# A change to a kernel

A Trainium2 kernel in raw Bass. Each change is traced through the code before it is run; then its result is given, and at the end why.

## The inputs

From the reference program:

~~~python
D_MODEL = 1024
BATCH = 1
SEQ = 256
DEPTH = 2
CHUNK = 64
LEFT_CHUNKS = 8
BAND = (LEFT_CHUNKS + 1) * CHUNK
HEAD_DIM = 64
N_HEADS_A = 8
N_HEADS_C = 8
WIDTH_A = N_HEADS_A * HEAD_DIM
WIDTH_C = N_HEADS_C * HEAD_DIM
POOL_WINDOWS = (2, 4, 8, 16)
N_POOL_GROUPS = 4
POOL_GROUP_DIM = 128
WIDTH_B = N_POOL_GROUPS * POOL_GROUP_DIM
REL_CLIP = 128
N_REL = 2 * REL_CLIP + 1
N_BRANCHES = 3
D_FF = 2816
Q_BLOCK = 128
N_MOD = 9
EPS = 1e-6
NEG_INF = -1e30
SPLIT_SIZES = (WIDTH_A, WIDTH_A, WIDTH_A, WIDTH_B, WIDTH_C, WIDTH_C, WIDTH_C, N_HEADS_C, N_BRANCHES * D_MODEL)
D_IN = sum(SPLIT_SIZES)
SPLIT_POINTS = tuple(int(p) for p in np.cumsum(SPLIT_SIZES)[:-1])
HEADS_PER_GROUP = 8
DILATION_GROUPS = ((128, 1), (512, 4), (2048, 16))
N_GROUPS = len(DILATION_GROUPS)
N_ATTN_HEADS = N_GROUPS * HEADS_PER_GROUP
QKV_WIDTH = N_ATTN_HEADS * HEAD_DIM
ATTN_OUT = HEADS_PER_GROUP * HEAD_DIM
CONV_WIDTH = D_MODEL
CONV_K = 3
NUM_BUCKETS = 32
MAX_DISTANCE = 2048
BLOCK = 128
def setup_inputs(seed=0):
    out = dict(first_inputs(seed))
    for name, value in second_inputs(seed + 1).items():
        if name != "x":
            out[name + "_2"] = value
    return out
def setup_inputs(seed=0):
    import zlib
    import numpy as np
    out = dict(_drawn_inputs(seed))
    spreads = {}
    factors = {'qk_gain': 7.405, 'pool_scale': 3.37}
    for name, (base, spread) in spreads.items():
        noise = np.random.default_rng([zlib.crc32(name.encode()), seed]).standard_normal(out[name].shape)
        drawn = base * np.exp(spread * noise) if base else spread * noise
        out[name] = __import__('jax').numpy.asarray(drawn.astype(out[name].dtype))
    for name, factor in factors.items():
        out[name] = (out[name] * factor).astype(out[name].dtype)
    return out
~~~

## The kernel

This version passes the check below. Parts that the changes do not touch are left out, as marked.

~~~python
from contextlib import ExitStack
import numpy as np
import concourse.bass as bass
from concourse import mybir
F32 = mybir.dt.float32
F32R = mybir.dt.float32r
ALU = mybir.AluOpType
ACT = mybir.ActivationFunctionType
AX_X = mybir.AxisListType.X
P = 128
D = 1024
S = 256
# ... lines 13 to 15 left out
HEAD = 64
# ... lines 17 to 29 left out
def ffn_units():
    gate, up, down, n = [], [], [], 0
    for i, parts in enumerate(PARTS):
# ... lines 33 to 66 left out
HEADS = {"a": 16, "b": 8}
TURNS = {"a": 1, "b": 3}
TURN_STEP, VALUE_STEP = {"a": 2, "b": 1}, {"a": 3, "b": 2}
# ... lines 70 to 78 left out
    def __init__(self, sem, per, start=0):
        self.sem, self.start = sem, start
        self.base = [start + sum(per[k] for k in STAGES[:s]) for s in range(len(STAGES) + 1)]
    def at(self, s, k):
        return self.base[s] + k
def build(nc, t, out):
    ctx = ExitStack()
    with ctx:
# ... lines 87 to 93 left out
        proj = sb("proj", [P, 32, S])
# ... lines 95 to 122 left out
        cum_both = nc.alloc_sbuf_tensor_at("cum_both", [P, S], F32R, offset=bias_at + 4 * S)
# ... lines 124 to 130 left out
        pick = sb("pick", [P, 8], F32R)
# ... lines 132 to 144 left out
        proj_f, temp_f, tok_f = flat(proj[:, :, :]), temp[:, :], flat(tok[:, :, :])
        bank = [ps(f"bank{i}", [P, 512]) for i in range(4)]
        acc = ps("acc", [P, 2048])
# ... lines 148 to 152 left out
        def tokens(tt):
            return slice(P * tt, P * tt + P)
# ... lines 155 to 161 left out
        def score_places(kind, m):
            if kind == "b":
                return acc[:, 1024:1408], acc[:, 0:768]
            first = 512 * (m % 2)
            return acc[:, first:first + P], acc[:, first + P:first + 3 * P]
# ... lines 167 to 182 left out
        for s, kind in enumerate(STAGES):
# ... lines 184 to 211 left out
        chain = signal("chain")
# ... lines 213 to 248 left out
        scores_done = signal("scores_done", 0, 32, 16)
        logits_ready = signal("logits_ready", 0, 32, 16)
# ... lines 251 to 336 left out
        for s, kind in enumerate(STAGES):
# ... lines 338 to 341 left out
        for m, item in enumerate(items):
# ... lines 343 to 351 left out
        def _(sp):
# ... lines 353 to 386 left out
            for m, (what, s, k, part) in enumerate(items):
# ... lines 388 to 390 left out
                if what == "unit" and s in (0, 3) and k in (12, 15, 18, 21, 24):
# ... lines 392 to 394 left out
                    sp.dma_start(table_store[first_table:first_table + 4],
                                 tables[first_table:first_table + 4].unsqueeze(1).to_broadcast([4, P, TAB])
# ... lines 397 to 402 left out
        def _(act):
            activate = nc.scalar.activation
            def high(s, k):
# ... lines 406 to 416 left out
                elif s and k < 2:
                    act.wait_ge(scores_done.sem, scores_done.at(s, 0))
# ... lines 419 to 424 left out
            def modulate(s, k):
# ... lines 426 to 428 left out
                dst = gate_all if ada_pairs(s)[p][0] == "gate" else shift_all
                act.wait_ge(ada_used.sem, ada_used.at(s, p + 1))
                activate(dst[:, 512 * (p % 2):512 * (p % 2) + 512], ada_bank(s, p), ACT.Copy
# ... lines 432 to 515 left out
            def evacuate(s, j, tt, table, dst, func=ACT.Copy):
                activate(dst, bank[(BANK_A if STAGES[s] == "a" else BANK_B)[j] + tt][:, :], func
                         ).then_inc(taken.sem, 1)
            def attention(s, copy_gate, gates_from):
                kind, l = STAGES[s], (s // 3) % 2
                wide, turns, count = {"a": P, "b": 3 * P}[kind], TURNS[kind], HEADS[kind]
                def bias_load(i):
                    src = table_groups[i // 4][i % 4] if kind == "b" else table_rows[l * 20 + i]
                    dst = bias_t[:, i % 2, :]
                    dst = dst.rearrange("p (g n) -> p g n", g=3) if kind == "b" else dst[:, 0:S]
                    act.dma_start(dst, src).then_inc(bias_landed[i % 2].sem, 16)
                def out_part(m):
                    act.wait_ge(out_done.sem, out_done.at(s, m + 1))
                    tile, r0 = m // 2, HEAD * (m % 2)
                    activate(y_high[r0:r0 + HEAD, tile, :], small[r0:r0 + HEAD, S:2 * S], ACT.Copy
# ... lines 531 to 534 left out
                for i in range(count + VALUE_STEP[kind]):
# ... lines 536 to 546 left out
                    if i < count:
                        for half, logits in enumerate(logit_places(kind, i)):
                            c = 2 * (i % 2) + half
                            act.wait_ge(logits_ready.sem, logits_ready.at(s, 2 * i + half + 1))
# ... lines 551 to 574 left out
            def mixer_a(s):
# ... lines 576 to 587 left out
                def roots_of_heads(i, tt):
                    act.wait_ge(head_summed.sem, head_summed.at(s, 2 * i + tt + 1))
                    activate(head_root[:, tt, :], head_sq[:, tt, :], ACT.Sqrt, scale=1.0 / HEAD, bias=eps[:, 0:1]
                             ).then_inc(head_rooted.sem, 1)
                def heads_out(i, tt):
# ... lines 593 to 595 left out
                    activate(proj[:, 4 * i:4 * i + 4, tokens(tt)], fours(bank[BANK_A[j] + tt][:, :]), ACT.Copy,
# ... lines 597 to 620 left out
                for k in range(4, G_A):
# ... lines 622 to 656 left out
                    if k == 18:
                        act.wait_ge(cum_done.sem, cum_done.at(s, 2))
                        activate(cum_both[0:104, :], acc[0:104, 0:S], ACT.Copy, scale=-1.0).then_inc(cum_high.sem, 1)
# ... lines 660 to 668 left out
            def mixer_b(s):
# ... lines 670 to 691 left out
                for k in range(4, G_B):
# ... lines 693 to 706 left out
                    if 26 <= k:
                        i = k - 26
                        wait_used(s, k)
                        activate(flat(proj[:, 2 * i:2 * i + 2, :]), bank[i % 4][:, :], ACT.Copy,
                                 scale=HEAD ** -0.5 if i < 6 else 1.0).then_inc(qk_ready.sem, 1)
# ... lines 712 to 727 left out
            for half, dst in enumerate(first_bias):
                act.dma_start(dst, t["bias_ada"][0:1, 1024 * half:1024 * half + 1024]).then_inc(rows_landed.sem, 16)
# ... lines 730 to 737 left out
            for i in range(4):
                g = params[:, QKG + 2 * i:QKG + 2 * i + 1]
                activate(g, g, ACT.Copy, scale=HEAD ** -0.5).then_inc(c_ready.sem, 1)
# ... lines 741 to 751 left out
            for s, kind in enumerate(STAGES):
# ... lines 753 to 761 left out
        def _(dve):
# ... lines 763 to 820 left out
            def norm(s, tt):
# ... lines 822 to 830 left out
                for half in range(2):
                    w = half_of(work, tt, half)
                    c = slice(512 * half, 512 * half + 512)
# ... lines 834 to 840 left out
            def low_of_h(s, tt, half, merged=0):
                dve.wait_ge(h_high_ready.sem, h_high_ready.at(s, merged + 2 * tt + half + 1))
                dst = slice(4 * half, 4 * half + 4)
                tensor(h_low[:, dst, tokens(tt)], fours(bank[tt + 2 * half][:, :]),
                       h_high[:, dst, tokens(tt)].bitcast(F32), ALU.subtract).then_inc(h_ready.sem, 1)
# ... lines 846 to 849 left out
                norm(s, 0)
                first = 2 if s == 12 or STAGES[s] == "f" else 1
                if 0 < s < 12:
                    low(s, first)
                if s < 12:
                    low_of_h(s, 0, 0)
                    low_of_h(s, 0, 1)
                if s:
                    update(s - 1, 1, 0)
                    update(s - 1, 1, 1)
                if s == 0:
                    low(s, 2)
                elif s < 12:
                    low(s, first + 1)
                    if first == 1:
                        low(s, 3)
                norm(s, 1)
                if s == 0:
                    low(s, 3)
            def early(s):
                if s < 11:
                    low(s + 1, 0)
                    if STAGES[s + 1] == "f":
                        low(s + 1, 1)
            def ffn(s):
                def product(n, tt):
                    c = BLOCKS[n]
                    dve.wait_ge(silu_ready.sem, silu_ready.at(s, 2 * n + tt + 1))
                    if tt == 0:
                        dve.wait_ge(part_done.sem, part_done.at(s, 2 * n + 2))
                    else:
                        wait_used(s, UP[n] + PARTS[n] - 1)
                    tensor(hidden_at(tt, c), silu_at(tt, c), bank[2 + tt][:, 0:c], ALU.mult
                           ).then_inc(hidden_ready.sem, 1)
                def low_of_hidden(n, tt):
                    c = BLOCKS[n]
                    dst = slice(4 * (n % 2), 4 * (n % 2) + c // P)
                    dve.wait_ge(hidden_high.sem, hidden_high.at(s, 2 * n + tt + 1))
                    tensor(y_low[:, dst, tokens(tt)], fours(bank[2 + tt][:, 0:c]),
                           y_high[:, dst, tokens(tt)].bitcast(F32), ALU.subtract).then_inc(hidden_split.sem, 1)
                product(0, 0)
                for half in range(2):
                    low_of_h(s, 1, half)
                low(s, 4)
                low(s, 5)
                low_of_hidden(0, 0)
                product(0, 1)
                low(s, 6)
                low(s, 7)
                for n in range(1, LAST + 1):
                    for k in range(GATE[n], DOWN[n - 1] + (PARTS[n - 1] if n < LAST else 0)):
                        if k == GATE[n]:
                            if n > 1:
                                low_of_hidden(n - 1, 0)
                            low_of_hidden(n - 1, 1)
                        if k == DOWN[n - 1] - 1:
                            product(n, 0)
                            product(n, 1)
                        low(s, k + 4)
                        scale_ready(s, k)
                low_of_hidden(LAST, 0)
                low_of_hidden(LAST, 1)
                scale_ready(s, DOWN[LAST - 1] + 1)
                early(s)
            def attention(s, gates_from):
                kind = STAGES[s]
                groups, ago, count, values = {"a": 1, "b": GROUPS2}[kind], TURN_STEP[kind], HEADS[kind], VALUE_STEP[kind]
                grouped = lambda a: a.rearrange("p (g n) -> p g n", g=groups)
                def out_part(m):
                    tile, r0 = m // 2, HEAD * (m % 2)
                    dve.wait_ge(y_high_ready.sem, y_high_ready.at(s, m + 1))
                    tensor(y_low[r0:r0 + HEAD, tile, :], small[r0:r0 + HEAD, S:2 * S],
                           y_high[r0:r0 + HEAD, tile, :].bitcast(F32), ALU.subtract).then_inc(y_ready.sem, 1)
                def logits(m):
                    forget = m >= 8
                    if m >= ago:
                        dve.wait_ge(turned_done.sem, turned_done.at(s, TURNS[kind] * (m - ago + 1)))
                    if not forget:
                        dve.wait_ge(bias_landed[m % 2].sem, bias_landed[m % 2].at(s, 16 * (m // 2 + 1)))
                    if kind == "a" and not forget:
# ... lines 930 to 936 stand in the diff
                                         op0=ALU.add, op1=ALU.add))
                        else:
                            bias = grouped(bias_t[:, m % 2, 0:groups * S])
                            if half == 0:
                                bias = bias[:, :, 128:256]
                            linked(tensor(grouped(logit), grouped(score), bias, ALU.add))
                        nc.vector.tensor_reduce(neg_top[:, c:c + 1], logit, AX_X, ALU.max, negate=True
                                                ).then_inc(logits_ready.sem, 1)
                def normalize(m):
                    for half, logit in enumerate(logit_places(kind, m)):
                        c = 2 * (m % 2) + half
                        dve.wait_ge(exp_ready.sem, exp_ready.at(s, 2 * m + half + 1))
                        linked(nc.vector.reciprocal(share[:, c:c + 1], total[:, c:c + 1]))
                        nc.vector.tensor_scalar(logit, logit, share[:, c:c + 1], None, ALU.mult
                                                ).then_inc(probs_ready.sem, 1)
                for i in range(count + values):
                    if kind == "b" and i >= values:
                        out_part(i - values)
                    if i < count:
                        logits(i)
                    if kind == "a" and 1 <= i <= count:
                        normalize(i - 1)
                    if kind == "a" and i >= values:
                        out_part(i - values)
                    if i % 2 and 3 <= i <= count + 1:
                        low(s, gates_from + (i - 1) // 2 + 3)
                    if kind == "a" and SUM_HEAD <= i < SUM_HEAD + 8:
                        sum_step(s, 5, i - SUM_HEAD)
                    if kind == "b" and i < count:
                        normalize(i)
            def merge(s, tt, half, group, last_unit, gates, first=False, last=False):
                acc_wait(s, 3 * group, last_unit, tt, half)
                w, g = half_of(work, tt, half), gate_at(gates, tt, half)
                if first:
                    tensor(w, acc_at(tt, half), g, ALU.mult).then_inc(acc_taken.sem, 1)
                    return
                part = temp[:, 512 * half:512 * half + 512]
                tensor(part, acc_at(tt, half), g, ALU.mult).then_inc(acc_taken.sem, 1)
                taken_before = 4 * group + 2 * tt + half
                dve.wait_ge(acc_taken.sem, acc_taken.at(s, taken_before + 1))
                add = tensor(w, w, part, ALU.add)
                if last:
                    add.then_inc(normed.sem, 1)
            def mixer_a(s):
                l = (s // 3) % 2
                def heads_in(i):
                    j = QK_A[i]
                    for tt in range(TT):
                        dve.wait_ge(head_squared.sem, head_squared.at(s, 2 * i + tt + 1))
                        nc.vector.tensor_reduce(head_sq[:, tt, :],
                                                temp[:, 512 * tt:512 * tt + 512].rearrange("p (h e) -> p h e", e=HEAD),
                                                AX_X, ALU.add).then_inc(head_summed.sem, 1)
                    for tt in range(TT):
                        dve.wait_ge(head_rooted.sem, head_rooted.at(s, 2 * i + tt + 1))
                        linked(nc.vector.reciprocal(head_rstd[:, tt, :], head_root[:, tt, :]))
                        tensor(hidden_at(tt, 512).rearrange("p (h e) -> p h e", e=HEAD),
                               bank[BANK_A[j] + tt][:, :].rearrange("p (h e) -> p h e", e=HEAD),
                               head_rstd[:, tt, :].unsqueeze(2).to_broadcast([P, 8, HEAD]), ALU.mult
                               ).then_inc(head_normed.sem, 1)
                for half in range(2):
                    low_of_h(s, 1, half)
                for k in range(4):
                    low(s, k + 4)
                for k in range(4, G_A):
                    if k == 5:
                        for g in range(4):
                            dve.wait_ge(pool_d_done.sem, pool_d_done.at(s, 1))
                            nc.vector.tensor_copy(proj[:, 8 + g, :], acc[:, 512 * g:512 * g + S]
                                                  ).then_inc(pool_d_ready.sem, 1)
                    if k == 6:
                        for g in range(4):
                            dve.wait_ge(pool_high.sem, pool_high.at(s, g + 1))
                            fused(out=y_low[:, g, :], in0=acc[:, 512 * g + S:512 * g + 2 * S],
                                  scalar=params[:, POOLS + 4 * l + g:POOLS + 4 * l + g + 1],
                                  in1=y_high[:, g, :].bitcast(F32), op0=ALU.mult, op1=ALU.subtract
                                  ).then_inc(pool_ready.sem, 1)
                    if k == 14:
                        dve.wait_ge(f_done.sem, f_done.at(s, 1))
                        linked(nc.vector.tensor_scalar(f_val, acc[0:8, 0:S], f_bias[:, l:l + 1], None, ALU.add))
                        fused(out=f_abs, in0=f_val, scalar=-1.0, in1=f_val, op0=ALU.mult, op1=ALU.max
# ... lines 1017 to 1022 left out
                    if k == 17:
                        dve.wait_ge(logf_turned.sem, logf_turned.at(s, 1))
                        turned_f = acc[:, S:S + 16].rearrange("p (t h) -> p t h", t=TT)
                        nc.vector.tensor_copy(logf.rearrange("p t (b e) -> p t b e", b=4)[:, :, :, 0:8],
                                              turned_f.unsqueeze(2).to_broadcast([P, TT, 4, 8])
                                              ).then_inc(logf_ready.sem, 1)
                    if k == 19:
# ... lines 1030 to 1032 left out
                        for r in (32, 96):
                            fused(out=cum_both[r:r + 8, :], in0=acc[r:r + 8, 0:S], scalar=-1.0,
                                  in1=cum_both[r:r + 8, :].bitcast(F32), op0=ALU.mult, op1=ALU.subtract
# ... lines 1036 to 1069 left out
            def mixer_b(s):
                l = (s // 3) % 2
                def conv(i):
# ... lines 1073 to 1075 left out
                    for tap in range(3):
                        for a in range(2):
                            d = 2 * i + a
                            dst = temp[:, S * a:S * a + S]
# ... lines 1080 to 1082 left out
                            if tap == 0:
                                ins = nc.vector.tensor_scalar(dst, u, w, None, ALU.mult)
                            else:
                                ins = fused(out=dst, in0=u, scalar=w, in1=dst, op0=ALU.mult, op1=ALU.add)
# ... lines 1087 to 1142 left out
            tensor(pick[:, :], pick_sum, ident[:, 96:104], ALU.add).then_inc(pick_ready.sem, 1)
# ... lines 1144 to 1146 left out
            nc.vector.tensor_copy(probs_t[:, 0:1024].rearrange("p (k n) -> p k n", k=8),
                                  c_act[:, 0, :].unsqueeze(2).to_broadcast([P, 8, P])).then_inc(c_spread.sem, 1)
            first_sum(0, 0)
            dve.wait_ge(table_landed.sem, 80)
            nc.vector.tensor_copy(tok_f[0:16, 0:P - 1], tok_f[0:16, P - 1:P].to_broadcast([16, P - 1])
# ... lines 1152 to 1165 left out
            for s, kind in enumerate(STAGES):
# ... lines 1167 to 1170 left out
        def _(pe):
            mm = nc.tensor.matmul
            def triple(dst, a_h, a_l, b_h, b_l, start):
                mm(dst, a_h, b_h, start=start, stop=False, skip_group_check=True)
                mm(dst, a_h, b_l, start=False, stop=False, skip_group_check=True)
                return mm(dst, a_l, b_h, start=False, stop=True, skip_group_check=True)
# ... lines 1177 to 1180 left out
            def block_unit(s, k, tt, dst, part=0, parts=2, fresh=False, first=0, end=None):
                split = 8 // parts
                wh, wl = weights(s, k, split)
                for kk in range(first, end or split):
# ... lines 1185 to 1187 left out
                    last = triple(dst, h_high[:, tile, tokens(tt)], h_low[:, tile, tokens(tt)],
# ... lines 1189 to 1195 left out
            def channel_unit(s, k, dst):
                wh, wl = weights(s, k, 8)
                for tile in range(8):
                    for i in range(2):
                        c = slice(P * i, P * i + P)
                        last = triple(dst[:, S * i:S * i + S], wh[:, tile, c], wl[:, tile, c],
                                      h_high[:, tile, :], h_low[:, tile, :], tile == 0 and i == 0)
                last.then_inc(used.sem, 1)
            def row_unit(s, k, tt, src, tiles, start=False, last=False, taken_before=None, halves=(0, 1)):
                wh, wl = weights(s, k, 2)
                for half in halves:
                    if taken_before is not None:
                        pe.wait_ge(acc_taken.sem, acc_taken.at(s, taken_before + 2 * tt + half + 1))
                    c = slice(512 * half, 512 * half + 512)
# ... lines 1210 to 1226 left out
            def ada(s, k):
                p = ADA_AT[STAGES[s]].get(k)
                if p is None or p >= len(ada_pairs(s)):
                    return
                pe.wait_ge(ada_part.sem, ada_part.at(s, 8 * (p + 1)))
                pe.wait_ge(mod_ready.sem, mod_ready.at(s, p))
                if STAGES[s] == "f":
                    block_now = max(n for n in range(LAST + 1) if GATE[n] < k)
                    pe.wait_ge(silu_ready.sem, silu_ready.at(s, 2 * block_now + 2))
                mm(ada_bank(s, p), ones, ada_sum[:, :], start=True, stop=True, skip_group_check=True
                   ).then_inc(ada_used.sem, 1)
            def mod_wait(s, p):
                pe.wait_ge(mod_ready.sem, mod_ready.at(s, min(p, len(ada_pairs(s)))))
            def ffn(s):
                def gate(n, tt, part):
                    if n and part == 0:
                        pe.wait_ge(silu_ready.sem, silu_ready.at(s, 2 * (n - 1) + tt + 1))
                        if tt == 1:
                            mod_wait(s, sum(k < GATE[n] for k in ADA_AT["f"]))
                    block_unit(s, GATE[n] + part, tt, bank[tt][:, 0:BLOCKS[n]], part, PARTS[n], n == 0)
                def up(n, tt, part, first=0, end=None):
                    if n and part == 0:
                        pe.wait_ge(hidden_split.sem, hidden_split.at(s, 2 * (n - 1) + tt + 1))
                    block_unit(s, UP[n] + part, tt, bank[2 + tt][:, 0:BLOCKS[n]], part, PARTS[n], False, first, end)
                def turn_hidden(n, tt):
                    pe.wait_ge(hidden_ready.sem, hidden_ready.at(s, 2 * n + tt + 1))
                    src = hidden_at(tt, BLOCKS[n])
                    for j in range(BLOCKS[n] // P):
                        last = nc.tensor.transpose(bank[2 + tt][:, P * j:P * j + P], src[:, P * j:P * j + P], ident)
                    last.then_inc(hidden_turned.sem, 1)
                def down(n, part, tt, halves=(0, 1)):
                    if part == 0:
                        pe.wait_ge(hidden_split.sem, hidden_split.at(s, 2 * n + tt + 1))
                    first = 4 * (n % 2) + 2 * part
                    row_unit(s, DOWN[n] + part, tt, y, (first, first + 1), start=n == 0 and part == 0,
                             last=n == LAST and part == PARTS[n] - 1, halves=halves)
                gate(0, 0, 0)
                gate(0, 0, 1)
                up(0, 0, 0)
                up(0, 0, 1, 0, 2)
                turn_h(s, 1, 0)
                turn_h(s, 1, 1)
                up(0, 0, 1, 2)
                gate(0, 1, 0)
                gate(0, 1, 1)
                turn_hidden(0, 0)
                up(0, 1, 0)
                up(0, 1, 1)
                for n in range(1, LAST + 1):
                    for part in range(PARTS[n]):
                        gate(n, 0, part)
                        if n == 1:
                            turn_hidden(0, 1)
                        gate(n, 1, part)
                    for part in range(PARTS[n]):
                        up(n, 0, part)
                        up(n, 1, part)
                        ada(s, UP[n] + part)
                    if n == LAST:
                        break
                    for part in range(PARTS[n - 1]):
                        for tt in range(TT):
                            down(n - 1, part, tt)
                        ada(s, DOWN[n - 1] + part)
                    turn_hidden(n, 0)
                    turn_hidden(n, 1)
                down(LAST - 1, 0, 0)
                turn_hidden(LAST, 0)
                down(LAST - 1, 1, 0)
                ada(s, DOWN[LAST - 1] + 1)
                turn_hidden(LAST, 1)
                down(LAST, 0, 0)
                down(LAST, 1, 0)
                down(LAST - 1, 0, 1)
                down(LAST - 1, 1, 1)
                down(LAST, 0, 1)
                down(LAST, 1, 1, (0,))
                turn_next(s)
                down(LAST, 1, 1, (1,))
            def attention(s, gate_unit):
# ... lines 1307 to 1330 stand in the diff
                        n = turns * m + part
                        if part < 2:
                            pe.wait_ge(probs_ready.sem, probs_ready.at(s, 2 * m + (part + 1 if kind == "b" else 2)))
                        if n >= 2:
                            pe.wait_ge(turned_ready.sem, turned_ready.at(s, n - 1))
                        for j, g3 in enumerate((part,) if kind == "b" else (0, 1, 2)):
                            for g in range(groups):
                                c = o + (P * g if g3 == 0 else wide + S * g + P * (g3 - 1))
                                d = wide * j + P * g
                                last = nc.tensor.transpose(turned[n % 2][:, d:d + P], temp[:, c:c + P], ident)
                        last.then_inc(turned_done.sem, 1)
                def values(m):
                    o = 576 * (m % 2) if kind == "a" else 0
                    if m:
                        pe.wait_ge(y_ready.sem, y_ready.at(s, m))
                    pe.wait_ge(turned_ready.sem, turned_ready.at(s, turns * (m + 1)))
                    base = 1024 if m >= 8 else 0
                    for half in range(2):
                        parts = [(0, 0)] if half == 0 else [(0, 1), (1, 2)]
                        todo = [(g, kt, g3) for kt, g3 in parts for g in range(groups)]
                        for j, (g, kt, g3) in enumerate(todo):
                            c = (512 * g if kind == "b" else base) + P * (m % 8 // 2)
                            p0 = o + wide * g3 + P * g
                            last = mm(small[:, S + P * half:S + P * half + P], tok[:, kt, c:c + P],
                                      probs_t[:, p0:p0 + P], start=j == 0, stop=j == len(todo) - 1,
                                      skip_group_check=True)
                    last.then_inc(out_done.sem, 1)
                for i in range(count + ago):
                    if kind == "a" and 2 <= i < count + 2:
                        turn(i - 2)
                    if i < count:
                        scores(i)
                    if i >= ago:
                        values(i - ago)
                    if kind == "b" and 1 <= i <= count:
                        turn(i - 1)
                    if i < count:
                        gate_unit(i // 4, i // 2 % 2, i % 2)
            def last_rows(s, first):
                for half in range(2):
                    turn_h(s, 0, half, 4)
                for tt in range(TT):
                    for i in range(4):
                        if tt == 0 and i == 3:
                            for half in range(2):
                                turn_h(s, 1, half, 4)
                        if i % 2 == 0:
                            pe.wait_ge(h_ready.sem, h_ready.at(s, 4 + 2 * tt + i // 2 + 1))
                        for half in range(2):
                            row_unit(s, first + i, tt, h, (2 * i, 2 * i + 1), start=i == 0, last=i == 3,
                                     taken_before=(8 if STAGES[s] == "a" else 4) if i == 0 else None, halves=(half,))
                            if (tt, i, half) == (1, 3, 0):
                                turn_next(s)
            def mixer_a(s):
                def block(j, part, tt, fresh=False, first_row=0, end=None):
                    if part == 0 and j in (6, 7, 8, 9):
                        pe.wait_ge(qk_ready.sem, qk_ready.at(s, 2 * (j - 6) + tt + 1))
                    elif part == 0 and j >= 2:
                        before = {2: 0, 3: 1, 4: 2}.get(j, j - 1)
                        pe.wait_ge(taken.sem, taken.at(s, TAKEN_A.index((before, tt)) + 1))
                    block_unit(s, 2 * j + part, tt, bank[BANK_A[j] + tt][:, :], part, 2, fresh, first_row, end)
                def turn_heads(i):
                    j = QK_A[i]
                    for tt in range(TT):
                        pe.wait_ge(head_normed.sem, head_normed.at(s, 2 * i + tt + 1))
                        src = hidden_at(tt, 512)
                        for q in range(4):
                            last = nc.tensor.transpose(bank[BANK_A[j] + tt][:, P * q:P * q + P],
                                                       src[:, P * q:P * q + P], ident)
                        last.then_inc(head_turned.sem, 1)
                block(0, 0, 0, True)
                block(0, 1, 0, True)
                block(1, 0, 0)
                block(1, 1, 0, False, 0, 2)
                turn_h(s, 1, 0)
                turn_h(s, 1, 1)
                block(1, 1, 0, False, 2)
                block(0, 0, 1, True)
                block(0, 1, 1, True)
                block(1, 0, 1)
                block(1, 1, 1)
                for k in range(4, G_A):
# ... lines 1413 to 1421 left out
                    if k == 5:
# ... lines 1423 to 1425 left out
                        for g in range(4):
                            mm(acc[:, 512 * g:512 * g + S], tok[:, 0, 512 + P * g:512 + P * g + P],
                               proj_f[:, 384 * g:384 * g + S], start=True, stop=False, skip_group_check=True)
                            last = mm(acc[:, 512 * g + P:512 * g + S], tok[:, 1, 512 + P * g:512 + P * g + P],
                                      proj_f[:, 384 * g + S:384 * g + S + P], start=False, stop=True,
                                      skip_group_check=True)
                        last.then_inc(pool_d_done.sem, 1)
                    if k == 6:
                        for g in range(4):
                            pe.wait_ge(pool_d_ready.sem, pool_d_ready.at(s, g + 1))
                            last = mm(acc[:, 512 * g + S:512 * g + 2 * S], proj_f[:, 1536 + P * g:1536 + P * g + P],
                                      proj[:, 8 + g, :], start=True, stop=True, skip_group_check=True)
# ... lines 1438 to 1456 left out
                    if k == 18:
                        pe.wait_ge(logf_ready.sem, logf_ready.at(s, 1))
                        mm(acc[:, S + 32:S + 40], upto[:, 0:P], logf[:, 0, 0:8], start=True, stop=True,
                           skip_group_check=True)
                        mm(acc[:, S + 40:S + 48], upto[:, P:S], logf[:, 0, 0:8], start=True, stop=False,
                           skip_group_check=True)
                        mm(acc[:, S + 40:S + 48], upto[:, 0:P], logf[:, 1, 0:8], start=False, stop=True,
                           skip_group_check=True).then_inc(cum_done.sem, 1)
                        mm(acc[0:104, 0:S], logf[:, 0, 0:104], upto, start=True, stop=False, skip_group_check=True)
                        mm(acc[0:104, P:S], logf[:, 1, 0:104], upto[:, 0:P], start=False, stop=True,
                           skip_group_check=True).then_inc(cum_done.sem, 1)
# ... lines 1468 to 1546 left out
            mm(acc[0:24, 512:512 + TAB], tok_f[0:32, TAB:TAB + 24], tok_f[0:32, 2 * TAB:3 * TAB], start=True, stop=True
               ).then_inc(params_turned.sem, 1)
            pe.wait_ge(c_spread.sem, 1)
            for p in range(4):
                w = place8(first_places[p])
                if p % 2 == 0:
                    pe.wait_ge(first_part.sem, 8 * (p // 2 + 1))
                    mm(bank[p][:, :], ones, w[:, 0, :], start=True, stop=False, skip_group_check=True)
                else:
                    pe.wait_ge(first_landed[p].sem, 16)
                    for k in range(8):
                        mm(bank[p][:, :], probs_t[:, P * k:P * k + P], w[:, k, :], start=k == 0, stop=False,
                           skip_group_check=True)
                mm(bank[p][:, :], ones[0:1, :], first_bias[p // 2][:, 512 * (p % 2):512 * (p % 2) + 512], start=False, stop=True,
                   skip_group_check=True).then_inc(first_done.sem, 1)
            turn_h(0, 0, 0)
            turn_h(0, 0, 1)
            for s, kind in enumerate(STAGES):
                {"f": ffn, "a": mixer_a, "b": mixer_b}[kind](s)
def constants():
# ... lines 1567 to 1572 left out
    for g, w in enumerate(POOL_W):
# ... lines 1574 to 1584 left out
    for g, (window, step) in enumerate(((128, 1), (512, 4), (2048, 16))):
        seen = (dist >= 0) & (dist % step == 0) & (dist <= window)
        for half in range(2):
# ... lines 1588 to 1590 left out
def kernel(**inputs):
# ... lines 1592 to 1596 left out
    qk_gains = np.repeat(a["qk_gain"].reshape(8, 1, HEAD), 2, axis=1)
# ... lines 1598 to 1620 left out
~~~

## The check

Each version is built for the chip and then run in the instruction-level simulator with its race detector on. The run must end, and the outputs must be finite and agree with the reference within bounds. A version can fail by a data race, a semaphore race, a deadlock, NaN or inf, wrong values, a read of memory that it has not written, or a refusal by the build. The simulator fills memory that was never written with NaN and refuses most reads of bytes that still belong to an earlier tile. The race detector takes semaphore waits and drains, with what follows from them, as order. Queue order serves between TensorE's matmuls and transposes, except in the row-tile case below; on another engine it does not order a compute instruction's write after an earlier compute instruction's read, whatever the distance. It also counts as data races, when nothing orders them, two engines on one PSUM bank and 32-partition quadrant, reads included; two matmuls from different row tiles of one tiling mode into one bank and quadrant; and two Pool instructions in which different Q7 cores both read or both write the same 16 partitions, the cores being counted from each operand's start partition. A wait on an engine's compute instruction covers its earlier compute instructions. Most reads of SBUF or PSUM bytes last written under another tensor's name are refused, padding included.

## Change 1, to the kernel above

~~~diff
--- before.py
+++ after.py
@@ -930,7 +930,8 @@
                         linked(nc.vector.memset(bias_t[0:HEAD, m % 2, 192:256], NEG))
                     for half, (score, logit) in enumerate(zip(score_places(kind, m), logit_places(kind, m))):
                         c = 2 * (m % 2) + half
-                        dve.wait_ge(scores_done.sem, scores_done.at(s, 2 * m + (half + 1 if kind == "b" else 2)))
+                        dve.wait_ge(scores_done.sem, scores_done.at(s, 2 * m + half + 1 if kind == "b" else
+                                                                    2 * (m - m % 2) + 4))
                         if forget:
                             bias = causal[:, 128:256] if half == 0 else causal[:, 0:256]
                             linked(fused(out=logit, in0=score, scalar=cum_q[:, half, m - 8:m - 7], in1=bias,
@@ -1307,24 +1308,40 @@
                 kind = STAGES[s]
                 groups, turns, count, ago = {"a": 1, "b": GROUPS2}[kind], TURNS[kind], HEADS[kind], VALUE_STEP[kind]
                 wide = P * groups
-                def scores(m):
+                def score(m, half):
                     forget = m >= 8
                     h_no = m % 8
                     rows_ = slice(HEAD * (h_no % 2), HEAD * (h_no % 2) + HEAD)
-                    if m >= (1 if kind == "b" else 2):
-                        pe.wait_ge(logits_ready.sem, logits_ready.at(s, 2 * (m if kind == "b" else m - 1)))
-                    for half, dst in enumerate(score_places(kind, m)):
-                        w = P * (1 + half)
-                        for g in range(groups):
-                            qt, kt = (4 * g, 12 + 4 * g) if kind == "b" else ((8, 12) if forget else (0, 4))
-                            last = mm(dst[:, w * g:w * g + w], proj[rows_, qt + h_no // 2, P * half:P * half + P],
-                                      proj[rows_, kt + h_no // 2, 0:w], start=True, stop=not forget,
-                                      skip_group_check=True)
-                        if forget:
-                            at = slice(rows_.start, rows_.start + 40)
-                            last = mm(dst[:, 0:w], pick[at, h_no:h_no + 1].to_broadcast([40, P]), cum_both[at, 0:w],
-                                      start=False, stop=True, skip_group_check=True)
-                        last.then_inc(scores_done.sem, 1)
+                    dst = score_places(kind, m)[half]
+                    w = P * (1 + half)
+                    for g in range(groups):
+                        qt, kt = (4 * g, 12 + 4 * g) if kind == "b" else ((8, 12) if forget else (0, 4))
+                        last = mm(dst[:, w * g:w * g + w], proj[rows_, qt + h_no // 2, P * half:P * half + P],
+                                  proj[rows_, kt + h_no // 2, 0:w], start=True, stop=not forget,
+                                  skip_group_check=True)
+                    return last
+                def forget_score(m, half):
+                    at = slice(HEAD * (m % 2), HEAD * (m % 2) + 40)
+                    w = P * (1 + half)
+                    return mm(score_places(kind, m)[half][:, 0:w], pick[at, m - 8:m - 7].to_broadcast([40, P]),
+                              cum_both[at, 0:w], start=False, stop=True, skip_group_check=True)
+                def scores(m):
+                    if kind == "b":
+                        if m:
+                            pe.wait_ge(logits_ready.sem, logits_ready.at(s, 2 * m))
+                        for half in range(2):
+                            score(m, half).then_inc(scores_done.sem, 1)
+                        return
+                    if m % 2:
+                        return
+                    if m:
+                        pe.wait_ge(logits_ready.sem, logits_ready.at(s, 2 * m))
+                    for half in range(2):
+                        last = [score(m, half), score(m + 1, half)]
+                        if m >= 8:
+                            last = [forget_score(m, half), forget_score(m + 1, half)]
+                        last[0].then_inc(scores_done.sem, 1)
+                        last[1].then_inc(scores_done.sem, 1)
                 def turn(m):
                     o = 576 * (m % 2) if kind == "a" else 0
                     for part in range(turns):
~~~

### Trace

1. The diff, hunk by hunk.
   - DVE `logits`: the wait on `scores_done` becomes `2 * m + half + 1 if kind == "b" else 2 * (m - m % 2) + 4`.
   - PE `attention`: `scores(m)` is split into `score(m, half)`, `forget_score(m, half)` and a new `scores(m)`. For kind "a" a pair of heads is issued at even m. Touched: `acc` banks 0 and 1 (columns 0:384 and 512:896), `proj`, `pick` and `cum_both` as operands, and the semaphores `scores_done` and `logits_ready`. No buffer is new and no space grows.

2. Parsing of the DVE wait. The conditional binds looser than the sums, so "b" waits for 2m+half+1, which is the old value. For "a": m=0 and m=1 wait for 4, m=6 and 7 for 16, m=14 and 15 for 32. The stage total for "a" is 32 (`signal("scores_done", 0, 32, 16)`), so no base moves. The ACT wait at `scores_done.at(s, 0)` still names the sum of the earlier stages.

3. Increments on PE. Each pair runs `for half in range(2)`, with one increment on `last[0]` and one on `last[1]`: 4 per pair. Eight pairs, m=0,2,...,14, give 32; odd m returns without work. For m<8 the increments sit on the `score` matmuls. For m>=8 `last` is rebound to the `forget_score` pair, so they sit on the closing matmuls. `then_inc` on `last[0]` is called after `last[1]` was emitted, but it attaches to the instruction object it is called on. Head 0 of the pair therefore increments at its own completion.

4. Can different increments meet the DVE wait early? At m=4 it asks for 12. The pairs at 0, 2 and 4 give exactly 12. The pair at 6 is held by `pe.wait_ge(logits_ready.sem, logits_ready.at(s, 2 * m))` with 12, which needs logits 5 complete. So the count cannot pass 12 while logits 4 or 5 waits, and all four matmul groups of the pair are needed to reach it. The page on TensorE states that MATMULs start and complete in program order. The wait covers both banks.

5. Do two row tiles meet in a bank? Even m uses `rows_` 0:64 and `score_places` gives `first` = 0, so bank 0. Odd m uses rows 64:128 and `first` = 512, so bank 1. `forget_score` uses `at` 0:40 with bank 0 and 64:104 with bank 1. In the new order (m, half 0), (m+1, half 0), forget m, forget m+1, each bank still sees one row-tile position only. `score_places(kind, m)` and `m % 2` agree with `h_no % 2` because 8 is even. No row-tile conflict inside the pair.

6. Accumulation bits. The Trainium skill's PSUM page says a `first_mm` matmul clears the bits of its whole bank over the quadrants it writes. At m=8, half 0: `score(8, 0)` starts bank 0, `score(9, 0)` starts bank 1, `forget_score(8, 0)` adds in bank 0 columns 0:128, and `forget_score(9, 0)` adds in bank 1. Nothing starts in bank 0 between `score(8, 0)` and its forget term. Only then does `score(8, 1)` clear bank 0 again, by which time half 0 is finished and its data stays. Had all four starts come first, half 0's term would have overwritten; the loop over `half` outside prevents that.

7. Operand equality. The old `pick` column `h_no` is m-8 for m>=8, and the new slice is `m - 8:m - 7`. The old `at` was `rows_.start` to +40, the same as `HEAD * (m % 2)`. Widths 128 and 256 are unchanged. Stop flags: `stop=not forget` as before. Kind "b" has 8 heads, so `forget` never holds, and its three groups are issued as before with one increment per half after the last.

8. Overwriting scores still being read. Old: scores(m) waited for logits m-2, whose bank it reused. New: the pair (2, 3) waits for `logits_ready` 4, so logits 0 and 1 have both read. The pair (14, 15) waits for 28, covering logits 12 and 13. `logits_ready` is incremented by the `tensor_reduce`, whose DVE queue predecessor is the read of the score. That wait covers both banks.

9. Can the stronger wait deadlock? At even i PE now needs logits(i-1). Just before, in the same trip, PE runs `turn(i - 2)`, which waits `probs_ready` at 2(i-2)+2. DVE signals that in `normalize(i - 2)`, inside its trip i-1, after `logits(i-1)`. So for i=2, 8 or 14 the new wait is met by the time `turn` passes. Logits(i-1) itself needs the pair issued at i-2 and `turned_done` for i-2 turns, i.e. turn(i-3), issued in PE trip i-1. No cycle arises. At i=0 there is no wait; at i=16 and later `scores` is not called.

10. Earlier start of odd heads. Head 1 now runs in trip 0, before `gate_unit(0, 0, 0)`. Does its data exist? It reads `proj` tiles 0 and 4, rows 64:128. `heads_out` writes `proj[:, 4 * i:4 * i + 4, tokens(tt)]` with all 128 partitions in one instruction, the same instructions head 0 depends on. Head 9 reads tiles 8 and 12 like head 8, plus `cum_both` 64:104. ACT wrote rows 0:104 in one instruction, and DVE fixed rows 32 and 96 in one loop before attention.

11. Bank 1 before head 1: who last reads it? The printed reads include the pool copies and the pool `fused` reads (k 5 and 6), many trips before attention. The f, logf and cum work uses columns 0:304, all in bank 0. Merges also read `acc_at`, whose banks and PE waits before attention are left out. The old scores(1) had no wait of its own either; only a wait inside the unseen `gate_unit` could have been lost. Nothing printed shows such a dependence.

12. Overlap of other engines with banks 0 and 1 during attention: DVE reads both only after the pair has completed, and PE rewrites both only after both logits. This is stricter than before. The `temp` logit slots (`576 * (m % 2)`) still hang on `turned_done`, which is untouched.

13. Weighing. The counts match, the banks and row tiles are disjoint, the bits survive, and the new wait is implied by `turn`. The riskiest new access is head 1's early write to bank 1 in trip 0, for which the printed bank-1 readers lie far earlier. In the steady state, `logits_ready.at(s, 2 * m)` closes the reuse of both banks. The forecast is a pass, with a residual chance of a race on bank 1 through left-out lines.

Verdict before the run: it passes the check (chance of passing: 83 in 100).

### Result

The version passed the check. It also gave the right result on a Trainium2 chip.

## Why change 1 passed

A near version failed with a data race:

~~~text
PsumBankConflict: PSUM bank conflict (core 0): DVE READ(acc) and the earlier PE WRITE(acc) both use PSUM bank 4, partitions 0-31, and nothing orders them: the earlier instruction is PE instruction #1509 and engine DVE is only synchronized with PE instructions through #1508.
Prior Instruction I-11059 :  PE Matmult out=[dt.float32@acc_set+128:[[2048, 128], [1, 256]]] in=[dt.float32@proj_set+1024:[[8192, 64], [1, 256]], dt.float32@proj_set+128:[[8192, 64], [1, 128]]] start_tensor_calc=True stop_tensor_calc=True tile_size=(64, 128) tile_position=(0, 0)  update:S[scores_done]++1
[cut]
~~~

From that version to this one:

~~~diff
--- before.py
+++ after.py
@@ -932,5 +932,5 @@
                         c = 2 * (m % 2) + half
                         dve.wait_ge(scores_done.sem, scores_done.at(s, 2 * m + half + 1 if kind == "b" else
-                                                                    2 * (m - m % 2) + 2 * half + 2))
+                                                                    2 * (m - m % 2) + 4))
                         if forget:
                             bias = causal[:, 128:256] if half == 0 else causal[:, 0:256]
~~~

The easiest break is inside one pair. For kind "a", both halves of a head lie in one 2 KiB bank: `acc[:, first:first + P]` and `acc[:, first + P:first + 3 * P]`. For m < 8 PE issues (m, half 0), (m+1, half 0), (m, half 1), (m+1, half 1), so half 1 is still being written when half 0 is finished. The line that keeps DVE out is `2 * (m - m % 2) + 4`: for m = 0 it asks for 4, all four groups, before half 0 is read.

The near version had `2 * half + 2`: for m = 0 and half 0 it asked for 2. The message's prior instruction writes `acc_set+128` over 256 columns at tile position (0, 0) and increments `scores_done`; that is an even head's half 1, and DVE was ordered only through #1508, one instruction short of #1509. Bank 4 is likely acc's first bank, after `bank0` to `bank3`.

The deciding rule, given by the check and by the PSUM page of the Trainium skill, goes by bank and quadrant, so disjoint columns do not help. Reuse by the next pair is closed by `logits_ready.at(s, 2 * m)`, and `turn(i - 2)` already implies that wait, so no cycle forms.

The trace in hindsight. The forecast was right. Step 4 decided it: the count of 12 for m = 4 needs all four groups of the pair, and step 12 states the consequence, that DVE reads only after the pair is complete. Neither spells out that half 0's read would meet half 1's write in the same bank, which is what the near run showed. Step 13 named head 1's early write to bank 1 as the riskiest access; the near run points instead to the read of half 0. Step 11 rested on left-out lines (`gate_unit`, the merges' waits), and step 10 partly on unseen waits for `proj`. The pass settles both doubts for the simulator, and the right result on the chip agrees.

To carry over. When matmuls of two heads are interleaved and each head's halves share a PSUM bank, check that the reader's semaphore count covers the last matmul into that bank, not just the half it reads.
